# A change to a kernel

A Trainium2 kernel in raw Bass. Each change is traced through the code before it is run; then its result is given, and at the end why.

## The inputs

From the reference program:

~~~python
D_MODEL = 1024
BATCH = 1
SEQ = 256
DEPTH = 1
HEAD_DIM = 64
RWKV_HEADS = 12
RWKV_WIDTH = RWKV_HEADS * HEAD_DIM
DECAY_LORA = 64
ICLR_LORA = 64
GATE_LORA = 128
ATTN_GROUPS = ((128, 1), (512, 4), (2048, 16))
HEADS_PER_GROUP = 4
ATTN_HEADS = HEADS_PER_GROUP * len(ATTN_GROUPS)
ATTN_WIDTH = ATTN_HEADS * HEAD_DIM
ATTN_OUT_WIDTH = HEADS_PER_GROUP * HEAD_DIM
ATTN_BLOCK = 128
ROPE_THETA = 10000.0
D_FF = -(-8 * D_MODEL // (3 * 256)) * 256
SHIFT_WIDTH = 3 * RWKV_WIDTH + DECAY_LORA + ICLR_LORA + GATE_LORA
IN_WIDTH = SHIFT_WIDTH + 3 * ATTN_WIDTH + 2 * D_MODEL
NORM_EPS = 1e-6
GN_EPS = 64e-5
DEPTH_2 = 2
N_META = 16
BLOCK = 128
N_PAD = BLOCK - N_META
FOX_HEADS = 8
FOX_HEAD_DIM = D_MODEL // 16
FOX_WIDTH = FOX_HEADS * FOX_HEAD_DIM
GLA_HEADS = 4
GLA_WIDTH = D_MODEL // 2
GLA_DV = GLA_WIDTH // GLA_HEADS
GLA_DK = GLA_DV // 2
GLA_KWIDTH = GLA_HEADS * GLA_DK
GLA_GATE_RANK = 16
GLA_GATE_TEMP = 16.0
D_FF_2 = ((8 * D_MODEL // 3 + 127) // 128) * 128
def setup_inputs(seed=0):
    out = dict(first_inputs(seed))
    for name, value in second_inputs(seed + 1).items():
        if name != "x":
            out[name + "_2"] = value
    return out
def setup_inputs(seed=0):
    import zlib
    import numpy as np
    out = dict(_drawn_inputs(seed))
    spreads = {}
    factors = {'w2': 8.0,
     'lnx_b': 4.845,
     'g_gla_out_2': 11.777,
     'g_post_ffn1_2': 3.055,
     'g_pre_ffn2_2': 4.045,
     'g_post_ffn2_2': 5.836,
     'b_f_2': 46.968,
     'g_post_mix_2': 3.161}
    for name, (base, spread) in spreads.items():
        noise = np.random.default_rng([zlib.crc32(name.encode()), seed]).standard_normal(out[name].shape)
        drawn = base * np.exp(spread * noise) if base else spread * noise
        out[name] = __import__('jax').numpy.asarray(drawn.astype(out[name].dtype))
    for name, factor in factors.items():
        out[name] = (out[name] * factor).astype(out[name].dtype)
    return out
~~~

## The kernel

This version passes the check below. Parts that the changes do not touch are left out, as marked.

~~~python
from contextlib import ExitStack
import numpy as np
import concourse.bass as bass
from concourse import mybir
F32 = mybir.dt.float32
F32R = mybir.dt.float32r
ALU = mybir.AluOpType
ACT = mybir.ActivationFunctionType
AX = mybir.AxisListType.X
P = 128
D = 1024
KT = D // P
SEQ = 256
META = 16
TOK = META + SEQ
HD = 64
EPS = 1e-6
NEG = -1e30
RW = 768
RT = RW // P
SHIFT_TILES = 20
GN_EPS = 64e-5
DECAY = float(np.exp(-0.5))
# ... lines 24 to 26 left out
FT = FF // P
GROUPS = ((128, 1), (512, 4), (2048, 16))
LAYERS = 2
FOX_PAIRS = 4
# ... lines 31 to 36 stand in the diff
ADA_RING_EARLY = 2
ADA_PRELOADED = ADA_FIRST + ADA_MORE
ADA_LAST = 24 - ADA_PRELOADED
ADA_K = 16
IN1, AB, OUT, GU, DOWN = 27, 8, 4, 22, 8
assert ADA_LAST == IN1 // 2
IN1_PEELED = ADA_MORE + ADA_RING_EARLY
SINGLES, IN2 = 3, 19
IN2_GATES = 8
M_AB1 = IN1
M_OUT1 = M_AB1 + AB
M_GU1 = M_OUT1 + OUT
M_DOWN1 = M_GU1 + GU
M_LAYER = M_DOWN1 + DOWN
L_GUA, L_DOWNA = 0, GU
L_SINGLE = GU + DOWN
L_IN = L_SINGLE + SINGLES
L_AB = L_IN + IN2
L_OUT = L_AB + AB
L_GUB = L_OUT + OUT
L_DOWNB = L_GUB + GU
# ... lines 58 to 60 left out
T_FQ, T_FK, T_FV, T_GQ, T_GK, T_GV, T_GR, T_GA, T_GB = 0, 4, 8, 12, 14, 16, 20, 24, 32
def vector_table():
    at, cols = {}, 0
# ... lines 64 to 66 left out
        at[name] = (cols, n)
        cols += n
    first = cols
    for name, n in (("pre1", 8), ("post1", 8), ("pre_mix", 8), ("post_mix", 8), ("pre2", 8), ("post2", 8),
                    ("b_alpha", 2), ("b_f", 1), ("g_gla", 4)):
        at[name] = (cols, n)
# ... lines 73 to 75 left out
VEC, VEC_COLS, VEC_LAYER = vector_table()
CONST = {}
# ... lines 78 to 84 left out
def constants():
    c = np.zeros((P, CONST_COLS), np.float32)
    def put(name, a):
        at, n = CONST[name]
# ... lines 89 to 102 left out
        before, diag = q + P - k, q - k
# ... lines 104 to 125 left out
        self.half, self.par = half, par
    @classmethod
    def of(cls, m, loop=0):
# ... lines 129 to 135 left out
def section(eng, start, count, fn, loop=0, after=(None, None), unrolled=False):
# ... lines 137 to 146 left out
def allocate(k, nc, ctx):
    where = [16512]
    def at(name, shape, dt=F32, offset=None):
# ... lines 150 to 158 left out
    def chain(start, *items):
        out = []
        for name, shape, *dt in items:
            t, start = at(name, shape, dt[0] if dt else F32, offset=start)
            out.append(t)
        return out, start
# ... lines 165 to 168 left out
    k.const = fixed("const", [P, CONST_COLS])
# ... lines 170 to 173 left out
    norm_at = where[0]
# ... lines 175 to 178 left out
    k.mean_ones = fixed("mean_ones", [P, P])
# ... lines 180 to 191 left out
    (k.a_hi, k.a_lo, k.sig, k.t_ff, k.a_ff), end = chain(
        arena, ("a_hi", [P, FT, TOK], F32R), ("a_lo", [P, FT, TOK], F32R), ("sig", [P, 2, TOK]),
        ("t_ff", [P, 2, TOK]), ("a_ff", [P, 2, TOK]))
# ... lines 195 to 199 left out
    (k.ada_first,), end = chain(ada_at, ("ada_first", [P, ADA_PRELOADED, ADA_K * P]))
    k.ada_slot = k.ada_first[:, ADA_FIRST, :]
    assert h_end - 4 * KT * TOK <= ada_at and late <= ada_at + 4 * ADA_FIRST * ADA_K * P
    (k.qs, k.kz), end = chain(h_at, ("qs", [P, 3, SEQ]), ("kz", [P, 3, 2, SEQ]),)
    (k.vs, k.vz, k.s_att), end = chain(
        end, ("vs", [P, 3, SEQ]), ("vz", [P, 3, 2, 2, P]), ("s_att", [P, 2, 3, SEQ]))
# ... lines 206 to 210 left out
    (k.bon, k.gate, k.tmp), end = chain(
        qkv_at, ("bon", [P, RT, SEQ]), ("gate", [P, RT, SEQ]), ("tmp", [P, RT, SEQ]))
    assert end <= late
    (k.beta, k.kap), rest = chain(late, ("beta", [P, RT, SEQ]), ("kap", [P, RT, SEQ]))
    (k.sw, k.kk, k.reset, k.w2p, k.a2p), end2 = chain(
        h_at, ("sw", [P, RT, SEQ]), ("kk", [P, RT, SEQ]), ("reset", [P, SEQ]), ("w2p", [P, RW]), ("a2p", [P, RW]))
    (k.g2,), end2 = chain(end2, ("g2", [P, RW]))
# ... lines 218 to 248 left out
    (k.sel, k.per_head), end = chain(norm_end - 4 * (RT * 32 + SEQ), ("sel", [P, RT * 32]), ("per_head", [32, SEQ]))
    (k.spread,), _ = chain(h_end - 4 * RT * P, ("spread", [32, RT * P]))
    assert end2 <= h_end - 4 * RT * P and h_place <= h_end - 4 * RT * P
    (k.y1_hi, k.y1_lo), end = chain(arena, ("y1_hi", [P, KT, SEQ], F32R), ("y1_lo", [P, KT, SEQ], F32R))
    assert end <= arena + 4 * SHIFT_TILES * (SEQ + 1)
    (k.p2, k.y_hi, k.y_lo), mix_at = chain(
        arena, ("p2", [P, 40, TOK]), ("y_hi", [P, KT, TOK], F32R), ("y_lo", [P, KT, TOK], F32R))
    (k.small, k.wal, k.gcum), end = chain(mix_at, ("small", [P, TOK]), ("wal", [P, 256]), ("gcum", [P, 2, TOK]))
    (k.gst, k.cum, k.lf), end = chain(end, ("gst", [P, 2, 3, GLA_N]), ("cum", [P, TOK]), ("lf", [P, TOK]))
# ... lines 258 to 269 stand in the diff
        k.mix_rest, ("fstat", [P, 2, 4]), ("fy", [P, 2, TOK]))
    assert end <= top
    k.g = ({}, {})
    place, place2, place3 = h_at, norm_at, k.mix_rest
    for s in range(2):
        for name, shape in (("kz", [P, 2, TOK]), ("vt", [GLA_C, GLA_N, 2, P]), ("kt", [GLA_C, GLA_N, P]),
                            ("state", [P, P]), ("scaled", [P, 3, 2, P])):
            (k.g[s][name],), place = chain(place, (f"gla_{name}{s}", shape))
        for name, shape in (("at", [GLA_C, GLA_N, 2, GLA_C]), ("o", [P, 2, TOK])):
            (k.g[s][name],), place2 = chain(place2, (f"gla_{name}{s}", shape))
        (k.g[s]["sq"],), place3 = chain(place3, (f"gla_sq{s}", [P, 2, TOK]))
    assert place <= h_end and place2 <= norm_end and place3 <= gr_at, (place, h_end, place2, norm_end, place3, gr_at)
    k.acc = ctx.enter_context(nc.psum_tensor("acc", [P, 4, 512], F32))
    k.mb = ctx.enter_context(nc.psum_tensor("mb", [P, 4, 512], F32))
    k.stat = k.mb[:, 3, 0:TOK]
def semaphores(k, sem):
# ... lines 286 to 322 left out
    k.yl_ready = sem("yl_ready")
    k.t_ready = sem("t_ready")
# ... lines 325 to 400 left out
    k.y_ready = sem("y_ready")
# ... lines 402 to 404 left out
    k.fox_tok_evac = sem("fox_tok_evac")
# ... lines 406 to 411 left out
    k.fox_pv = sem("fox_pv")
# ... lines 413 to 418 left out
def const(k, name, rows=slice(0, P)):
    at, n = CONST[name]
    return k.const[rows, at:at + n]
def vec(k, name, t=0, layer=None, n=1, rows=slice(0, P)):
    at = VEC[name][0]
# ... lines 424 to 426 left out
def load(k, sp, par, half, dram, size):
    sp.dma_start(k.land[:, par, 0:size * P], dram).then_inc(k.landed[par], 16)
def load_section(k, sp, start, count, dram, size, loop=0):
    def one(i, p, _):
        sp.wait_ge(k.lo_ready, p.count(1))
        load(k, sp, p.par, p.half, dram(i), size)
    section(sp, start, count, one, loop)
def products_before(n):
    return n - len(ADA_TENSOR)
def load_with_ada(k, sp, d):
    def ada(n, slot, used, landed=k.ada_landed):
        sp.wait_ge(k.ada_products, products_before(used + 1))
        sp.dma_start(slot, flat(d["w_ada"], n)).then_inc(landed, 16)
    def panel(i, p):
        sp.wait_ge(k.lo_ready, p.count(1))
# ... lines 442 to 456 left out
def program_sync(k, sp, d):
    W = slice(META, TOK)
    sp.dma_start(k.vec[:, :], d["vec"]).then_inc(k.vec_loaded, 16)
    sp.dma_start(k.x[:, :, W], d["x"]).then_inc(k.x_loaded, 16)
    for i in range(ADA_PRELOADED):
        if i == ADA_FIRST - 2:
            load(k, sp, 0, None, flat(d["w_in"], 0), IN_K)
        if i == ADA_FIRST:
            load(k, sp, 1, None, flat(d["w_in"], 1), IN_K)
        sp.dma_start(k.ada_first[:, i, :], flat(d["w_ada"], i)).then_inc(k.ada_first_landed[i], 16)
    load_with_ada(k, sp, d)
    load_section(k, sp, M_AB1, AB, lambda i: flat(d["w_ab"], i), AB_K)
# ... lines 469 to 475 stand in the diff
            load_section(k, sp, M_LAYER + start, count, lambda i: flat(d[name], l * n + i + first), size, q)
        part(L_GUA, GU, "w_gu1_2", GU_K)
        part(L_DOWNA, DOWN, "w_down1_2", DOWN_K)
        part(L_SINGLE, SINGLES, "w_in_single_2", AB_K)
        part(L_IN, IN2, "w_in_2", IN_K)
        part(L_AB, AB, "w_ab_2", AB_K)
        part(L_OUT, OUT, "w_out_2", OUT_K)
        part(L_GUB, GU, "w_gu2_2", GU_K)
        part(L_DOWNB, DOWN, "w_down2_2", DOWN_K)
    sp.wait_ge(k.x_ready, KT * (2 + 3 * LAYERS))
    sp.dma_start(d["out"], k.x[:, :, W]).then_inc(k.stored, 16)
    sp.wait_ge(k.stored, 16)
def split_hi(k, act, p, size):
    for par in (0, 1):
# ... lines 490 to 492 left out
    k.nc.scalar.activation(k.w_hi[:, p.par, 0:size * P], k.land[:, p.par, 0:size * P],
                           ACT.Copy).then_inc(k.hi_ready, 1)
def split_lo(k, dve, p, size):
    dve.wait_ge(k.hi_ready, p.count(1))
    k.nc.vector.tensor_tensor(k.w_lo[:, p.par, 0:size * P], k.land[:, p.par, 0:size * P],
                              k.w_hi[:, p.par, 0:size * P].bitcast(F32), ALU.subtract).then_inc(k.lo_ready, 1)
# ... lines 499 to 504 left out
def tile_mm(k, out, par, tile, hi, lo, start, stop):
    c = slice(tile * P, (tile + 1) * P)
    mm = k.nc.tensor.matmul
    mm(out, k.w_hi[:, par, c], hi, start=start, stop=False)
    mm(out, k.w_hi[:, par, c], lo, start=False, stop=False)
    return mm(out, k.w_lo[:, par, c], hi, start=False, stop=stop)
def pe_project(k, pe, start, count, tiles, W, loop=0, ada=False, ready=None):
    n = W.stop - W.start
    def one(i, p, _):
        panel_begin(k, pe, p)
        for o in range(tiles):
            for t in range(KT):
                last = tile_mm(k, k.acc[:, 2 * p.par + o, 0:n], p.par, o * KT + t, k.h_hi[:, t, W],
                               k.h_lo[:, t, W], t == 0, t == KT - 1)
        last.then_inc(k.panel_done, 1)
        if ada and p.par == 1:
            ada_n = p.half + (ADA_PRELOADED - 1)
            pe_ada(k, pe, ada_n, 1, products_before(ada_n + 1))
    peeled = 0
    if ready is not None:
        p = Panel.of(start, loop)
        panel_begin(k, pe, p)
        for t in range(KT):
            pe.wait_ge(ready[0], ready[1] + (t + 1))
            for o in range(tiles):
                last = tile_mm(k, k.acc[:, 2 * p.par + o, 0:n], p.par, o * KT + t, k.h_hi[:, t, W],
                               k.h_lo[:, t, W], t == 0, t == KT - 1)
        last.then_inc(k.panel_done, 1)
        peeled = 1
    section(pe, start + peeled, count - peeled, one, loop)
# ... lines 535 to 550 left out
def pe_ada(k, pe, n, slot, products):
    pe.wait_ge(k.ada_products, products)
    for o in range(2):
        last = k.nc.tensor.matmul(k.mb[:, 2, bass.ds(n * 2 + o, 1)], k.sq_post[:, 2 * slot, o * P:(o + 1) * P],
                                  k.mean_ones[:, 0:1], start=True, stop=True)
    last.then_inc(k.ada_done, 1)
# ... lines 557 to 586 left out
def pe_down(k, pe, start, W, first, loop=0):
# ... lines 588 to 590 left out
    for t in range(FT):
        pe.wait_ge(k.al_ready, first + (t + 1))
        last = tile_mm(k, k.acc[:, 2 * p.par, 0:n], p.par, t, k.a_hi[:, t, W], k.a_lo[:, t, W],
                       t == 0, t == FT - 1)
    last.then_inc(k.panel_done, 1)
    def one(i, p, _):
        panel_begin(k, pe, p)
        for t in range(FT):
            last = tile_mm(k, k.acc[:, 2 * p.par, 0:n], p.par, t, k.a_hi[:, t, W], k.a_lo[:, t, W],
# ... lines 600 to 611 stand in the diff
def pe_stat(k, pe, i, W):
    pe.wait_ge(k.sums_ready, i + 1)
    k.nc.tensor.matmul(k.mb[:, 3, 0:W.stop - W.start], k.mean_ones[:, :], k.ssum[:, W],
                       start=True, stop=True).then_inc(k.stat_done, 1)
def act_post_root(k, act, i, W):
    act.wait_ge(k.stat_done, i + 1)
    act_root(k, W)
# ... lines 619 to 625 left out
def act_pre_sums(k, act, i, W, updates=None):
    for t in range(KT):
        if updates is not None:
            act.wait_ge(k.x_ready, updates * KT + (t + 1))
# ... lines 630 to 633 left out
def act_pre(k, act, i, W, shift=None, updates=None):
    act_pre_sums(k, act, i, W, updates)
    act_pre_split(k, act, i, W, shift)
def act_pre_split(k, act, i, W, shift=None):
# ... lines 638 to 644 left out
def dve_pre(k, dve, i, W, gain, shift=None):
    dve_rstd(k, dve, i * 2, W)
    dve_pre_apply(k, dve, i, W, gain, shift)
def dve_pre_apply(k, dve, i, W, gain, shift=None):
# ... lines 649 to 670 left out
def act_products(k, act, i, start, tiles, W, size, nxt, loop=0):
    n = W.stop - W.start
    def one(t, p, ahead_size):
        act.wait_ge(k.panel_done, p.count(3))
        for o in range(tiles):
            k.nc.scalar.activation(k.sq_post[:, 2 * p.par + o, W], k.acc[:, 2 * p.par + o, 0:n],
                                   ACT.Square).then_inc(k.sq_post_ready, 1)
        ahead(split_hi, k, act, p, ahead_size, size)
    section(act, start, KT // tiles, one, loop, nxt)
def dve_products(k, dve, i, start, tiles, W, size, nxt, loop=0):
    n = W.stop - W.start
    v = k.nc.vector
    def one(idx, p, ahead_size):
        dve.wait_ge(k.panel_done, p.count(3))
        for o in range(tiles):
            t = idx * tiles + o
            f = k.f[:, bass.ds(t, 1), W].rearrange("p a n -> p (a n)")
            dve.wait_ge(k.sq_post_ready, i * KT + (t + 1))
            v.tensor_copy(f, k.acc[:, 2 * p.par + o, 0:n])
            r = v.tensor_tensor(k.ssum[:, W], k.ssum[:, W], k.sq_post[:, 2 * p.par + o, W], ALU.add)
            if o == tiles - 1:
                r.then_inc(k.acc_free, 1)
            dve.drain()
        ahead(split_lo, k, dve, p, ahead_size, size)
    section(dve, start, KT // tiles, one, loop, (nxt[0], None))
def dve_post(k, dve, i, W, gain, late=None, loop=0):
    v = k.nc.vector
    v.drain().then_inc(k.sums_ready, 1)
    dve_rstd(k, dve, i * 2 + 1, W)
    for t in range(0, KT, 2):
        for u in (t, t + 1):
            v.scalar_tensor_tensor(k.f[:, u, W], k.f[:, u, W], gain(u), k.rstd[:, W], ALU.mult, ALU.mult)
        dve.drain()
        for u in (t, t + 1):
            v.tensor_tensor(k.x[:, u, W], k.x[:, u, W], k.f[:, u, W], ALU.add).then_inc(k.x_ready, 1)
    v.memset(k.ssum[:, :], 0.0)
    if late is not None:
        split_lo(k, dve, Panel.of(late[0], loop), late[1])
    dve.drain()
def act_gate_up(k, act, i, start, W, nxt, loop=0):
    n = W.stop - W.start
    def one(t, p, ahead_size):
        act.wait_ge(k.panel_done, p.count(3))
        k.nc.scalar.activation(k.sig[:, p.par, W], k.acc[:, 2 * p.par, 0:n], ACT.Sigmoid).then_inc(k.sig_ready, 1)
        ahead(split_hi, k, act, p, ahead_size, GU_K)
        act.wait_ge(k.acc_free, p.count(3))
        k.nc.scalar.activation(k.a_hi[:, bass.ds(t, 1), W].rearrange("p a n -> p (a n)"), k.a_ff[:, p.par, W],
                               ACT.Copy).then_inc(k.ah_ready, 1)
    section(act, start, GU, one, loop, nxt)
def dve_gate_up(k, dve, i, start, W, nxt, loop=0):
    n = W.stop - W.start
    v = k.nc.vector
    def one(t, p, ahead_size):
# ... lines 724 to 732 left out
        v.tensor_tensor(k.a_lo[:, a, W].rearrange("p a n -> p (a n)"), k.a_ff[:, p.par, W],
                        k.a_hi[:, a, W].rearrange("p a n -> p (a n)").bitcast(F32),
                        ALU.subtract).then_inc(k.al_ready, 1)
    section(dve, start, GU, one, loop, nxt)
def act_ffn(k, act, i, gu, down, post, W, nxt, loop=0):
    act_gate_up(k, act, i, gu, W, (DOWN_K, DOWN_K), loop)
    act_products(k, act, post, down, 1, W, DOWN_K, nxt, loop)
    act_post_root(k, act, post, W)
def dve_ffn(k, dve, i, gu, down, post, W, gain, nxt, loop=0):
    dve_gate_up(k, dve, i, gu, W, (DOWN_K, DOWN_K), loop)
    dve_products(k, dve, post, down, 1, W, DOWN_K, nxt, loop)
    late = None if nxt[1] is None else (down + DOWN + 1, nxt[1])
    dve_post(k, dve, post, W, gain, late, loop)
def pe_ffn(k, pe, i, pre, gu, down, W, loop=0):
    pe_pre(k, pe, pre, W)
    pe_project(k, pe, gu, GU, 2, W, loop, ready=(k.hl_ready, pre * KT))
    pe_down(k, pe, down, W, i * FT, loop)
    pe_stat(k, pe, pre, W)
def act_ahead_only(k, act, start, count, size, nxt, loop=0):
    section(act, start, count, lambda t, p, s: ahead(split_hi, k, act, p, s, size), loop, nxt)
def act_copy_out(k, act, start, count, tiles, dst, n, size, nxt, loop=0, signal=None):
    def one(i, p, ahead_size):
        ahead(split_hi, k, act, p, ahead_size, size)
        act.wait_ge(k.panel_done, p.count(3))
        k.nc.scalar.activation(dst(i), k.acc[:, 2 * p.par:2 * p.par + tiles, 0:n], ACT.Copy).then_inc(k.acc_free, 1)
# ... lines 758 to 760 left out
def dve_copy_out(k, dve, start, count, tiles, dst, n, size, nxt, loop=0, signal=None):
    def one(i, p, ahead_size):
        dve.wait_ge(k.panel_done, p.count(3))
        k.nc.vector.tensor_copy(dst(i), k.acc[:, 2 * p.par:2 * p.par + tiles, 0:n]).then_inc(k.acc_free, 1)
# ... lines 765 to 768 left out
def dve_merge(k, dve, i, start, n, ga, gb, W, nxt, loop=0):
    v = k.nc.vector
    def one(t, p, ahead_size):
        dve.wait_ge(k.panel_done, p.count(3))
        v.tensor_tensor(k.upd[:, 0, 0:n], ga(t), k.acc[:, 2 * p.par, 0:n], ALU.mult)
        v.tensor_tensor(k.upd[:, 1, 0:n], gb(t), k.acc[:, 2 * p.par + 1, 0:n], ALU.mult).then_inc(k.acc_free, 1)
        dve.drain()
        v.tensor_tensor(k.sq_post[:, p.par, 0:n], k.upd[:, 0, 0:n], k.upd[:, 1, 0:n],
                        ALU.add).then_inc(k.merged, 1)
        ahead(split_lo, k, dve, p, ahead_size, AB_K)
        dve.drain()
        dve.wait_ge(k.yh_ready, i * KT + (t + 1))
        a = bass.ds(t, 1)
        v.tensor_tensor(k.h_lo[:, a, W].rearrange("p a n -> p (a n)"), k.sq_post[:, p.par, 0:n],
                        k.h_hi[:, a, W].rearrange("p a n -> p (a n)").bitcast(F32),
                        ALU.subtract).then_inc(k.yl_ready, 1)
    section(dve, start, AB, one, loop, nxt)
def act_merge(k, act, i, start, n, W, nxt, loop=0):
    def one(t, p, ahead_size):
        ahead(split_hi, k, act, p, ahead_size, AB_K)
        act.wait_ge(k.merged, i * KT + (t + 1))
        k.nc.scalar.activation(k.h_hi[:, bass.ds(t, 1), W].rearrange("p a n -> p (a n)"),
                               k.sq_post[:, p.par, 0:n], ACT.Copy).then_inc(k.yh_ready, 1)
    section(act, start, AB, one, loop, nxt)
def tile(a, i, cols=slice(None), rows=slice(0, P)):
    return a[rows, bass.ds(i, 1), cols].rearrange("p a n -> p (a n)")
def over(a, n, axis=1):
    return a.unsqueeze(axis).broadcast_to([a.shape[0], n, a.shape[1]])
HALVES = (slice(0, HD), slice(HD, P))
def att_transposed(k, h, i, n):
    if i < 4:
        bank, at = (k.mb[:, 0, :], k.acc[:, 3, :])[h], i * P
    else:
        bank, at = k.mb[:, 3, :], (2 * h + i - 4) * P
# ... lines 803 to 893 left out
def dve_att(k, dve):
# ... lines 895 to 897 left out
    with dve.Fori(0, 2) as hp:
# ... lines 899 to 933 left out
        v.tensor_copy(tile(k.yb_keep, hp), k.acc[:, 0, 0:SEQ]).then_inc(k.pv_evac, 1)
# ... lines 935 to 946 left out
def pool_rwkv(k, pool, d):
# ... lines 948 to 956 left out
    g.memset(k.reset[:, 0:SEQ:CHUNK], 0.0).then_inc(k.t_ready, 1)
def pe_pair_sums(k, pe, ready, src, done):
    pe.wait_ge(ready, 1)
    s = src[:, :, :].rearrange("p t n -> p (t n)")
    for b in range(3):
        last = k.nc.tensor.matmul(k.mb[:, b, :], const(k, "pair_ones"), s[:, b * 512:(b + 1) * 512],
                                  start=True, stop=True)
    last.then_inc(done, 1)
def pe_head_sums(k, pe, ready, src, done):
    pe.wait_ge(ready, 1)
    for c in range(RT):
        last = k.nc.tensor.matmul(k.acc[0:32, 3, 0:SEQ], k.sel[:, c * 32:(c + 1) * 32], src[:, c, :],
                                  start=c == 0, stop=c == RT - 1)
    last.then_inc(done, 1)
def pe_head_spread(k, pe, ready, done):
    pe.wait_ge(ready, 1)
    for c in range(RT):
        last = k.nc.tensor.matmul(k.acc[:, c // 2, (c % 2) * SEQ:(c % 2 + 1) * SEQ],
                                  k.spread[:, c * P:(c + 1) * P], k.per_head[:, :], start=True, stop=True)
# ... lines 976 to 978 left out
def pe_rwkv_prep(k, pe):
# ... lines 980 to 992 left out
    pe.wait_ge(k.lora_evac, RT)
    pe_pair_sums(k, pe, k.bon_in, k.c1, k.bon_sum)
def act_rwkv_prep(k, act):
# ... lines 996 to 998 left out
        last = a(k.tmp[:, t, :], k.p_in[:, T_K + t, x], ACT.Square, scale=vec(k, "k_k", t))
# ... lines 1000 to 1004 left out
    a(k.per_head[:, :], k.acc[0:32, 3, 0:SEQ], ACT.Sqrt).then_inc(k.kk_root, 1)
    a(k.p_in[:, T_G, x], k.p_in[:, T_G, x], ACT.Sigmoid).then_inc(k.wg_ready, 1)
    for c in range(RT):
# ... lines 1008 to 1011 left out
        a(k.gate[:, c, :], k.mb[:, b + 1, 0:SEQ], ACT.Copy).then_inc(k.lora_evac, 1)
# ... lines 1013 to 1016 left out
def dve_rwkv_prep(k, dve):
# ... lines 1018 to 1026 left out
    dve.wait_ge(k.lora_evac, RT)
    dve.wait_ge(k.t_ready, 1)
# ... lines 1029 to 1033 left out
    tt(sw, c1, sw, ALU.subtract).then_inc(k.c_ready, 1)
# ... lines 1035 to 1046 left out
        last = v.scalar_tensor_tensor(k.c1[:, t, :], k.p_in[:, T_R + t, x], vec(k, "r_k", t), k.kap[:, t, :],
                                      ALU.mult, ALU.mult)
# ... lines 1049 to 1069 left out
        last = engine.memset(k.m[s][name][:, :, :], 0.0)
# ... lines 1071 to 1084 left out
ROUNDS = 6
def pe_rwkv_pairs(k, pe):
# ... lines 1087 to 1093 left out
    with pe.Fori(0, RT // 2) as j:
# ... lines 1095 to 1120 left out
        for r in range(ROUNDS):
            for s in STREAMS:
# ... lines 1123 to 1128 left out
                for c in range(NCH):
                    if r < ROUNDS - 1:
                        mm(bank[:, 0, c_(c, half)], m["xt_bd"][:, c, :], m["x_st"][:, c, :], start=True, stop=True)
                    lo = half if r == ROUNDS - 1 else 0
                    hi = half if r == 0 else P
# ... lines 1134 to 1323 left out
def act_rwkv_out(k, act):
    a = k.nc.scalar.activation
    act.wait_ge(k.y_evac, RT + 2)
    prologue(split_hi, k, act, M_AB1, AB_K)
    act.wait_ge(k.gn_sum, 2)
    a(k.per_head[:, :], k.acc[0:32, 3, 0:SEQ], ACT.Sqrt, bias=k.eps[0:32, 1:2],
      scale=1.0 / HD).then_inc(k.gn_root, 1)
    act.wait_ge(k.gn_norm, 1)
    for t in range(RT):
        last = a(k.c1[:, t, :], k.c1[:, t, :], ACT.Identity, bias=vec(k, "lnx_b", t), scale=vec(k, "lnx_w", t))
# ... lines 1334 to 1336 left out
    a(k.y1_hi[:, RT:KT, :], k.yb_keep[:, :, :], ACT.Copy).then_inc(k.gn_root, 1)
def dve_rwkv_out(k, dve):
# ... lines 1339 to 1352 left out
    tt(c4, c4, three_banks(k.acc), ALU.mult).then_inc(k.gn_norm, 1)
# ... lines 1354 to 1366 left out
        last = k.nc.tensor.matmul(k.mb[:, t, 0:TOK], k.wal[:, t * P:(t + 1) * P], k.small[:, :], start=True, stop=True)
# ... lines 1368 to 1392 left out
def dve_gates2_step(k, dve, l, step):
# ... lines 1394 to 1415 left out
    elif step == 5:
        for t in range(2):
            g = k.gcum[:, t, :].rearrange("p (n c) -> p n c", n=GLA_N)
            mid = g[:, :, GLA_C // 2:GLA_C // 2 + 1]
            v.tensor_tensor(k.e2[:, t, :].rearrange("p (n c) -> p n c", n=GLA_N), g,
                            mid.broadcast_to([P, GLA_N, GLA_C]), ALU.subtract)
            v.tensor_copy(k.gst[:, t, 0, :], mid.rearrange("p n c -> p (n c)"))
            v.tensor_copy(k.gst[:, t, 1, :], g[:, :, GLA_C - 1:GLA_C].rearrange("p n c -> p (n c)"))
            v.tensor_tensor(k.gst[:, t, 2, :], g[:, :, GLA_C - 1:GLA_C].rearrange("p n c -> p (n c)"),
                            mid.rearrange("p n c -> p (n c)"), ALU.subtract)
# ... lines 1426 to 1448 stand in the diff
def dve_branch_gates(k, dve, l, start, loop):
    def one(i, p, ahead_size):
# ... lines 1451 to 1459 stand in the diff
    pool.drain()
# ... lines 1461 to 1475 stand in the diff
            out = k.mb[:, h, 0:hi]
            nc.tensor.matmul(out, k.p2[:, T_FQ + i, lo:lo + P], k.fkz[:, i % 2, h, 0:hi], start=True, stop=False)
            nc.tensor.matmul(out, k.minus8[:, :], k.cumz[:, i * 2 + h, 0:hi],
# ... lines 1479 to 1485 stand in the diff
            pe.wait_ge(k.fox_norm, fox_nth(l, q, h))
            settle(k, pe)
            tr = (k.mb[:, 2, :], k.acc[:, 2, :])[h]
            for c in range(b + 1):
                clo, chi = BLOCKS[c]
# ... lines 1491 to 1502 stand in the diff
            settle(k, pe)
            for c in range(b + 1):
                clo, chi = BLOCKS[c]
                last = nc.tensor.matmul(k.acc[:, i % 2, lo:hi], k.fvz[0:chi - clo, i % 2, c, h, :],
                                        k.fpt[0:chi - clo, h, c, 0:n],
                                        start=(h == 0 and c == 0), stop=(h == 1 and c == b))
# ... lines 1509 to 1514 stand in the diff
        last.then_inc(k.fox_copy, 1)
    def values(i):
        act.wait_ge(k.fox_tok, l * FOX_PAIRS + (i + 1))
        for h in range(2):
            src = k.mb[:, 3, 0:3 * P].rearrange("p (c n) -> p c n", c=3)[:, :, HALVES[h]]
            a(k.fvz[0:META, i % 2, 0, h, HALVES[h]], src[0:META, 0], ACT.Copy)
            last = a(k.fvz[:, i % 2, 1:3, h, HALVES[h]], src[:, 1:3], ACT.Copy)
# ... lines 1522 to 1531 stand in the diff
            act.wait_ge(k.max_ready, fox_nth(l, q, h) + 8)
            if q > 0:
# ... lines 1534 to 1540 stand in the diff
            if q > 0:
                act.wait_ge(k.fox_pv, fox_nth(l, q - 1, h))
            tr = (k.mb[:, 2, :], k.acc[:, 2, :])[h]
            for c in range(b + 1):
                clo, chi = BLOCKS[c]
                last = a(k.fpt[0:chi - clo, h, c, 0:n], tr[0:chi - clo, c * P:c * P + n], ACT.Copy)
# ... lines 1547 to 1565 stand in the diff
        for h in range(2):
            dve.wait_ge(k.fox_sc, fox_nth(l, q, h))
            v.scalar_tensor_tensor(k.fs[0:n, h, 0:hi], k.mb[0:n, h, 0:hi], HD ** -0.5, mask[0:n, at:at + hi],
# ... lines 1569 to 1575 stand in the diff
            v.reciprocal(k.fstat[0:n, h, 2:3], k.fstat[0:n, h, 1:2])
# ... lines 1577 to 1583 stand in the diff
    output_lo(FOX_PAIRS - 1)
def pool_gla(k, pool):
    for s in STREAMS:
        k.nc.gpsimd.memset(k.g[s]["kz"][:, :, :], 0.0)
        k.nc.gpsimd.memset(k.g[s]["scaled"][:, :, :, :], 0.0).then_inc(k.gla_zero, 1)
def gla_chunk(n):
    return slice(n * GLA_C, (n + 1) * GLA_C)
def pe_gla(k, pe, l):
    nc = k.nc
    mm = nc.tensor.matmul
    ident = const(k, "ident")
# ... lines 1595 to 1634 left out
def act_gla(k, act, l):
# ... lines 1636 to 1660 left out
        last = a(k.g[s]["sq"][:, :, :], banks[s][:, 0:2, 0:TOK], ACT.Sqrt, bias=k.eps[:, 0:1], scale=float(D) / P)
        last.then_inc(k.gla_root, 1)
    for s in STREAMS:
        act.wait_ge(k.wh_y, nth(l, 1, 0, s))
        at = 4 + 2 * s
        a(k.y_hi[:, at:at + 2, :], k.g[s]["o"][:, :, :], ACT.Copy).then_inc(k.gyh_ready, 1)
def dve_gla(k, dve, l):
# ... lines 1668 to 1675 left out
            last = v.tensor_tensor(k.g[s]["at"][:, :, h, :],
                                   banks[s][0:GLA_C, 3 - h, 0:TOK].rearrange("p (n c) -> p n c", n=GLA_N),
                                   over(gm, GLA_N), ALU.mult)
# ... lines 1679 to 1701 left out
    for s in STREAMS:
# ... lines 1703 to 1710 left out
        v.tensor_tensor(o[:, :, :], o[:, :, :], k.gr_[:, 2 * s:2 * s + 2, :], ALU.mult).then_inc(k.wh_y, 1)
    dve.drain()
    for s in STREAMS:
        at = 4 + 2 * s
# ... lines 1715 to 1722 stand in the diff
    pe.sem_inc(k.panel_done, 2)
    pe.sem_inc(k.p_tr, 2)
    pe.sem_inc(k.pv_done, 2)
    pe.wait_ge(k.const_ready, 1)
    pe_pre(k, pe, 0, W1)
    pe.wait_ge(k.csig, 2)
    for i in range(ADA_FIRST // 2):
# ... lines 1730 to 1740 stand in the diff
    stage_end(k, pe, 2)
    pe_rwkv_prep(k, pe)
    stage_end(k, pe, 3)
# ... lines 1744 to 1771 stand in the diff
def program_scalar(k, act, d):
    nc = k.nc
    act.wait_ge(k.vec_loaded, 16)
# ... lines 1775 to 1777 left out
    act_pre_sums(k, act, 0, W1)
    prologue(split_hi, k, act, 0, IN_K)
    act_pre_split(k, act, 0, W1, lambda t: k.mod[:, t:t + 1])
# ... lines 1781 to 1795 left out
    stage_end(k, act, 4)
    act_merge(k, act, 0, M_AB1, SEQ, W1, (OUT_K, OUT_K))
    act_products(k, act, 0, M_OUT1, 2, W1, OUT_K, (GU_K, GU_K))
# ... lines 1799 to 1805 stand in the diff
        act_ffn(k, act, l * 2 + 1, M_LAYER + L_GUA, M_LAYER + L_DOWNA, l * 3 + 2, W2, (AB_K, AB_K), loop)
# ... lines 1807 to 1824 stand in the diff
    dve.sem_inc(k.acc_free, 2)
    dve.sem_inc(k.sq_used, 2)
    dve.sem_inc(k.pv_evac, 1)
# ... lines 1828 to 1833 left out
    v.tensor_scalar(k.csil_mean[:, :], k.csil[:, :], 1.0 / D, None, ALU.mult).then_inc(k.csig, 1)
# ... lines 1835 to 1847 left out
    dve.wait_ge(k.ada_done, ADA_FIRST + 2)
# ... lines 1849 to 1866 left out
    stage_end(k, dve, 4)
    dve_merge(k, dve, 0, M_AB1, SEQ, lambda t: tile(k.gates, t), lambda t: tile(k.gates, t + 8), W1, (OUT_K, OUT_K))
    dve_products(k, dve, 0, M_OUT1, 2, W1, OUT_K, (GU_K, GU_K))
# ... lines 1870 to 1876 stand in the diff
        prologue(split_lo, k, dve, M_LAYER, GU_K, loop)
        dve_pre(k, dve, l * 3 + 2, W2, gain("pre1"))
        dve_ffn(k, dve, l * 2 + 1, M_LAYER + L_GUA, M_LAYER + L_DOWNA, l * 3 + 2, W2, gain("post1"),
                (AB_K, AB_K), loop)
        dve_pre(k, dve, l * 3 + 3, W2, gain("pre_mix"))
        def single(i):
            return k.small[:, :].unsqueeze(1) if i == 0 else k.p2[:, i - 1:i, :]
        dve_copy_out(k, dve, M_LAYER + L_SINGLE, SINGLES, 1, single, TOK, AB_K, (IN_K, IN_K), loop)
        dve_copy_out(k, dve, M_LAYER + L_IN, IN2 - IN2_GATES, 2, lambda i: k.p2[:, bass.ds(i * 2 + 2, 2), :], TOK,
                     IN_K, (IN_K, IN_K), loop)
        dve.drain()
        dve_branch_gates(k, dve, l, M_LAYER + L_IN + IN2 - IN2_GATES, loop)
        stage_end(k, dve, l * 4 + 5)
        stage_end(k, dve, l * 4 + 6)
        dve_fox(k, dve, l)
# ... lines 1892 to 1903 stand in the diff
    g.memset(k.mean_ones[:, :], 1.0 / D)
    g.memset(k.eps[:, 0:1], EPS)
    g.memset(k.eps[:, 1:2], GN_EPS).then_inc(k.const_ready, 1)
    pool.wait_ge(k.ada_done, ADA_FIRST + 2)
    pool.dma_start(k.x[:, :, 0:META], d["meta"]).then_inc(k.meta_loaded, 16)
    pool.dma_start(k.const[:, :], d["const"]).then_inc(k.const_loaded, 16)
# ... lines 1910 to 1914 left out
    pool_rwkv(k, pool, d)
    stage_end(k, pool, 3)
    rwkv_zero(k, g, 0, ZEROED_LATE[:ZEROED_BY_POOL])
# ... lines 1918 to 1924 stand in the diff
        stage_end(k, pool, l * 4 + 6)
        stage_end(k, pool, l * 4 + 7)
        pool_gla(k, pool)
# ... lines 1928 to 1957 left out
def lay_out(x):
# ... lines 1959 to 1963 left out
    def put(name, a, layer=0):
        at, n = VEC[name]
# ... lines 1966 to 2026 left out
~~~

## The check

Each version is built for the chip and then run in the instruction-level simulator with its race detector on. The run must end, and the outputs must be finite and agree with the reference within bounds. A version can fail by a data race, a semaphore race, a deadlock, NaN or inf, wrong values, a read of memory that it has not written, or a refusal by the build. The simulator fills memory that was never written with NaN and refuses most reads of bytes that still belong to an earlier tile.

## Change 1, to the kernel above

~~~diff
--- before.py
+++ after.py
@@ -31,6 +31,7 @@
 GLA_C = 68
 GLA_N = TOK // GLA_C
 BLOCKS = ((0, 16), (16, 144), (144, 272))
+CUM_HI, CUM_LO, CUM_ROWS = slice(0, 8), slice(32, 40), 40
 GU_K, DOWN_K, IN_K, AB_K, OUT_K = 16, FT, 16, 8, 16
 ADA_FIRST, ADA_MORE = 8, 3
 ADA_TENSOR = (1, 3, 5, 7)
@@ -258,12 +259,12 @@
     k.mix_rest = end
     (k.e1, k.e2), end = chain(end, ("e1", [P, 2, TOK]), ("e2", [P, 2, TOK]))
     gr_at = end
-    (k.minus8, k.gr_), end = chain(end, ("minus8", [8, P]), ("gr_", [P, 4, TOK]))
+    (k.minus8, k.gr_), end = chain(end, ("minus8", [CUM_ROWS, P], F32R), ("gr_", [P, 4, TOK]))
     assert end <= top, (end, top)
     (k.fkz, k.fvz, k.fs, k.fp, k.fpt), end = chain(
         h_at, ("fkz", [P, 2, 2, TOK]), ("fvz", [P, 2, 3, 2, P]),
         ("fs", [P, 2, TOK]), ("fp", [P, 2, TOK]), ("fpt", [P, 2, 3, P]))
-    (k.cumz,), end2 = chain(norm_at, ("cumz", [8, 8, TOK]))
+    (k.cumz,), end2 = chain(norm_at, ("cumz", [CUM_ROWS, 8, TOK], F32R))
     assert end2 <= norm_end
     assert end <= h_end, (end, h_end)
     (k.fstat, k.fy), end = chain(
@@ -469,7 +470,7 @@
     load_section(k, sp, M_OUT1, OUT, lambda i: flat(d["w_out"], i), OUT_K)
     load_section(k, sp, M_GU1, GU, lambda i: flat(d["w_gu"], i), GU_K)
     load_section(k, sp, M_DOWN1, DOWN, lambda i: flat(d["w_down"], i), DOWN_K)
-    with sp.Fori(0, LAYERS) as l:
+    for l in range(LAYERS):
         q = l * (L_PANELS // 2)
         def part(start, count, name, size, each=None, first=0):
             n = count if each is None else each
@@ -600,12 +601,13 @@
                            t == 0, t == FT - 1)
         last.then_inc(k.panel_done, 1)
     section(pe, start + 1, DOWN - 1, one, loop)
-def pe_branches(k, pe, start, n, y_hi, y_lo, first, loop=0):
+def pe_branches(k, pe, start, W, y_hi, y_lo, first, loop=0):
+    n = W.stop - W.start
     def one(i, p, _):
         panel_begin(k, pe, p)
         for t in range(KT):
             b = int(t >= first)
-            last = tile_mm(k, k.acc[:, 2 * p.par + b, 0:n], p.par, t, y_hi[:, t, 0:n], y_lo[:, t, 0:n],
+            last = tile_mm(k, k.acc[:, 2 * p.par + b, 0:n], p.par, t, y_hi[:, t, W], y_lo[:, t, W],
                            t in (0, first), t in (first - 1, KT - 1))
         last.then_inc(k.panel_done, 1)
     section(pe, start, AB, one, loop)
@@ -1426,23 +1428,33 @@
         dve.drain()
         v.tensor_scalar(k.e2[:, :, :], k.e2[:, :, :], 80.0 * 16, -80.0 * 16, ALU.min, ALU.max).then_inc(k.gz_ready, 1)
     elif step == 6:
-        eye = const(k, "eye8", slice(0, 8))
-        v.memset(k.minus8[:, :], -float(HD) ** 0.5)
-        v.tensor_tensor(k.cumz[:, :, :], over(k.cum[0:8, :], 8), eye.unsqueeze(2).broadcast_to([8, 8, TOK]),
-                        ALU.mult)
+        eye = const(k, "eye8", slice(0, 8)).unsqueeze(2).broadcast_to([8, 8, TOK])
+        v.tensor_scalar(k.minus8[:, :], k.mean_ones[0:CUM_ROWS, :], -float(HD) ** 0.5 * D, None, ALU.mult)
+        v.memset(k.cumz[:, :, :].bitcast(F32), 0.0)
+        dve.drain()
+        v.tensor_copy(k.cumz[CUM_HI, 0, :], k.cum[0:8, :])
+        dve.drain()
+        hi, lo = (k.gcum[0:8, i, :] for i in range(2))
+        v.tensor_copy(hi, k.cumz[CUM_HI, 0, :].bitcast(F32))
+        dve.drain()
+        v.tensor_tensor(lo, k.cum[0:8, :], hi, ALU.subtract)
+        v.tensor_tensor(k.cumz[CUM_HI], over(hi, 8), eye, ALU.mult)
+        dve.drain()
+        v.tensor_tensor(k.cumz[CUM_LO], over(lo, 8), eye, ALU.mult)
     elif step == 7:
         dve.wait_ge(k.gexp_ready, l + 1)
         q, kk = k.p2[:, T_GQ:T_GQ + 2, :], k.p2[:, T_GK:T_GK + 2, :]
         v.scalar_tensor_tensor(q, q, HD ** -0.5, k.e1[:, :, :], ALU.mult, ALU.mult)
         v.tensor_tensor(kk, kk, k.e2[:, :, :], ALU.mult)
-def act_branch_gates(k, act, l, start, loop):
+def act_branch_gates(k, act, l, start, W, loop):
+    n = W.stop - W.start
     def one(i, p, ahead_size):
         ahead(split_hi, k, act, p, ahead_size, IN_K)
         if i == 0:
             act.wait_ge(k.acc_free, p.count(2))
         act.wait_ge(k.panel_done, p.count(3))
         at = T_GA + 2 * i
-        k.nc.scalar.activation(k.p2[:, at:at + 2, :], k.acc[:, 2 * p.par:2 * p.par + 2, 0:TOK],
+        k.nc.scalar.activation(k.p2[:, at:at + 2, W], k.acc[:, 2 * p.par:2 * p.par + 2, 0:n],
                                ACT.Sigmoid).then_inc(k.acc_free, 1)
         act_gates2_step(k, act, l, i)
     section(act, start, IN2_GATES, one, loop, (AB_K, AB_K), unrolled=True)
@@ -1451,9 +1463,16 @@
         ahead(split_lo, k, dve, p, ahead_size, IN_K)
         dve_gates2_step(k, dve, l, i)
     section(dve, start, IN2_GATES, one, loop, (AB_K, AB_K), unrolled=True)
-FOX_STEPS = [(i, b) for i in range(FOX_PAIRS) for b in range(3)]
+W1 = slice(META, TOK)
+W2 = slice(0, TOK)
+def mixed_columns(l):
+    return W2 if l + 1 < LAYERS else W1
+def fox_steps(l):
+    first = 0 if l + 1 < LAYERS else 1
+    return [(i, b) for i in range(FOX_PAIRS) for b in range(first, 3)], first
+FOX_MOST = 3 * FOX_PAIRS
 def fox_nth(l, q, h):
-    return l * (2 * len(FOX_STEPS)) + (2 * q + h + 1)
+    return l * (2 * FOX_MOST) + (2 * q + h + 1)
 def pool_fox(k, pool):
     k.nc.gpsimd.memset(k.fkz[:, :, :, :], 0.0)
     k.nc.gpsimd.memset(k.fvz[:, :, :, :, :], 0.0)
@@ -1461,15 +1480,16 @@
 def pe_fox(k, pe, l):
     nc = k.nc
     ident = const(k, "ident")
+    steps, first = fox_steps(l)
     def token_major(i):
         for b, (lo, hi) in enumerate(BLOCKS):
             last = nc.tensor.transpose(k.mb[0:hi - lo, 3, b * P:(b + 1) * P], k.p2[:, T_FV + i, lo:hi], ident)
         last.then_inc(k.fox_tok, 1)
     def scores(q):
-        i, b = FOX_STEPS[q]
+        i, b = steps[q]
         lo, hi = BLOCKS[b]
         for h in range(2):
-            if b == 0:
+            if b == first:
                 pe.wait_ge(k.fox_copy, l * FOX_PAIRS + (i + 1))
             if q > 0:
                 pe.wait_ge(k.fox_masked, fox_nth(l, q - 1, h))
@@ -1479,7 +1499,7 @@
                              start=False, stop=True).then_inc(k.fox_sc, 1)
     token_major(0)
     scores(0)
-    for q, (i, b) in enumerate(FOX_STEPS):
+    for q, (i, b) in enumerate(steps):
         lo, hi = BLOCKS[b]
         n = hi - lo
         for h in range(2):
@@ -1491,12 +1511,12 @@
                 last = nc.tensor.transpose(tr[0:chi - clo, c * P:c * P + n], k.fp[0:n, h, clo:chi],
                                            ident[0:n, 0:n])
             last.then_inc(k.fox_tr, 1)
-        if q + 1 < len(FOX_STEPS):
+        if q + 1 < len(steps):
             scores(q + 1)
+        pe.wait_ge(k.fox_tok_evac, l * FOX_PAIRS + (i + 1))
         if b == 1 and i + 1 < FOX_PAIRS:
             token_major(i + 1)
-        pe.wait_ge(k.fox_tok_evac, l * FOX_PAIRS + (i + 1))
-        if b == 0 and i > 1:
+        if b == first and i > 1:
             pe.wait_ge(k.t_ready, l * FOX_PAIRS + i)
         for h in range(2):
             pe.wait_ge(k.fox_pt, fox_nth(l, q, h))
@@ -1509,6 +1529,8 @@
             last.then_inc(k.fox_pv, 1)
 def act_fox(k, act, l):
     a = k.nc.scalar.activation
+    steps, first = fox_steps(l)
+    W = mixed_columns(l)
     def keys(i):
         for h, rows in enumerate(HALVES):
             last = a(k.fkz[rows, i % 2, h, :], k.p2[rows, T_FK + i, :], ACT.Copy)
@@ -1522,10 +1544,10 @@
         last.then_inc(k.fox_tok_evac, 1)
     def output(i):
         act.wait_ge(k.t_ready, l * FOX_PAIRS + (i + 2))
-        a(k.y_hi[:, i, :], k.fy[:, i % 2, :], ACT.Copy).then_inc(k.y_ready, 1)
+        a(k.y_hi[:, i, W], k.fy[:, i % 2, W], ACT.Copy).then_inc(k.y_ready, 1)
     keys(0)
     values(0)
-    for q, (i, b) in enumerate(FOX_STEPS):
+    for q, (i, b) in enumerate(steps):
         lo, hi = BLOCKS[b]
         n = hi - lo
         for h in range(2):
@@ -1534,7 +1556,7 @@
                 act.wait_ge(k.fox_tr, fox_nth(l, q - 1, h))
             a(k.fp[0:n, h, 0:hi], k.fs[0:n, h, 0:hi], ACT.Exp, bias=k.fstat[0:n, h, 0:1],
               accum_out=k.fstat[0:n, h, 1:2]).then_inc(k.fox_p, 1)
-        if b == 0 and i + 1 < FOX_PAIRS:
+        if b == first and i + 1 < FOX_PAIRS:
             keys(i + 1)
         for h in range(2):
             act.wait_ge(k.fox_tr, fox_nth(l, q, h))
@@ -1547,19 +1569,21 @@
             last.then_inc(k.fox_pt, 1)
         if b == 1 and i + 1 < FOX_PAIRS:
             values(i + 1)
-        if b == 0 and i > 0:
+        if b == first and i > 0:
             output(i - 1)
     output(FOX_PAIRS - 1)
 def dve_fox(k, dve, l):
     v = k.nc.vector
     mask = const(k, "mask_fox")
+    steps, first = fox_steps(l)
+    W = mixed_columns(l)
     def output(i):
-        dve.wait_ge(k.fox_pv, fox_nth(l, 3 * i + 2, 1))
-        v.tensor_copy(k.fy[:, i % 2, :], k.acc[:, i % 2, 0:TOK]).then_inc(k.t_ready, 1)
+        dve.wait_ge(k.fox_pv, fox_nth(l, steps.index((i, 2)), 1))
+        v.tensor_copy(k.fy[:, i % 2, W], k.acc[:, i % 2, W]).then_inc(k.t_ready, 1)
     def output_lo(i):
         dve.wait_ge(k.y_ready, l * FOX_PAIRS + (i + 1))
-        v.tensor_tensor(k.y_lo[:, i, :], k.fy[:, i % 2, :], k.y_hi[:, i, :].bitcast(F32), ALU.subtract)
-    for q, (i, b) in enumerate(FOX_STEPS):
+        v.tensor_tensor(k.y_lo[:, i, W], k.fy[:, i % 2, W], k.y_hi[:, i, W].bitcast(F32), ALU.subtract)
+    for q, (i, b) in enumerate(steps):
         lo, hi = BLOCKS[b]
         n = hi - lo
         at = (TOK - P) - lo
@@ -1569,7 +1593,7 @@
                                    ALU.mult, ALU.add).then_inc(k.fox_masked, 1)
             dve.drain()
             v.tensor_reduce(k.fstat[0:n, h, 0:1], k.fs[0:n, h, 0:hi], AX, ALU.max, negate=True).then_inc(k.max_ready, 1)
-        if b == 0 and i > 0:
+        if b == first and i > 0:
             output(i - 1)
         for h in range(2):
             dve.wait_ge(k.fox_p, fox_nth(l, q, h))
@@ -1577,7 +1601,7 @@
             dve.drain()
             v.tensor_scalar(k.fp[0:n, h, 0:hi], k.fp[0:n, h, 0:hi], k.fstat[0:n, h, 2:3], None,
                             ALU.mult).then_inc(k.fox_norm, 1)
-        if b == 1 and i > 0:
+        if b == first + 1 and i > 0:
             output_lo(i - 1)
     output(FOX_PAIRS - 1)
     dve.drain()
@@ -1715,8 +1739,6 @@
         dve.wait_ge(k.gyh_ready, nth(l, 1, 0, s))
         v.tensor_tensor(k.y_lo[:, at:at + 2, :], k.g[s]["o"][:, :, :], k.y_hi[:, at:at + 2, :].bitcast(F32),
                         ALU.subtract)
-W1 = slice(META, TOK)
-W2 = slice(0, TOK)
 def program_tensor(k, pe):
     pe.sem_inc(k.ada_done, 2)
     pe.sem_inc(k.tok_mm, 8)
@@ -1730,11 +1752,12 @@
         pe_ada_whole(k, pe, ADA_TENSOR[i])
         pe_ada(k, pe, 2 * i, i % 2, i + 1)
     pe_project(k, pe, 0, 1, 2, W1, ready=(k.hl_ready, 0))
-    for i in range(1, IN1_PEELED):
+    for i in range(1, IN1_PEELED + 2):
         pe_project(k, pe, i, 1, 2, W1)
-        n = ADA_FIRST + i - 1
-        pe_ada(k, pe, n, i % 2, products_before(n + 1))
-    pe_project(k, pe, IN1_PEELED, IN1 - IN1_PEELED, 2, W1, ada=True)
+        if i > 1:
+            n = ADA_FIRST + i - 2
+            pe_ada(k, pe, n, (i - 1) % 2, products_before(n + 1))
+    pe_project(k, pe, IN1_PEELED + 2, IN1 - IN1_PEELED - 2, 2, W1, ada=True)
     pe_ada(k, pe, ADA_PRELOADED + ADA_LAST - 1, 1, products_before(ADA_PRELOADED + ADA_LAST))
     stage_end(k, pe, 1)
     pe_att(k, pe)
@@ -1744,28 +1767,29 @@
     pe_rwkv_pairs(k, pe)
     pe_rwkv_out(k, pe)
     stage_end(k, pe, 4)
-    pe_branches(k, pe, M_AB1, SEQ, k.y1_hi, k.y1_lo, RT)
+    pe_branches(k, pe, M_AB1, slice(0, SEQ), k.y1_hi, k.y1_lo, RT)
     pe_project(k, pe, M_OUT1, OUT, 2, W1, ready=(k.yl_ready, 0))
     pe_stat(k, pe, 0, W1)
     pe_ffn(k, pe, 0, 1, M_GU1, M_DOWN1, W1)
-    with pe.Fori(0, LAYERS) as l:
+    for l in range(LAYERS):
+        W = mixed_columns(l)
         loop = l * (L_PANELS // 2)
         pe_ffn(k, pe, l * 2 + 1, l * 3 + 2, M_LAYER + L_GUA, M_LAYER + L_DOWNA, W2, loop)
         pe_pre(k, pe, l * 3 + 3, W2)
         pe_project(k, pe, M_LAYER + L_SINGLE, SINGLES, 1, W2, loop, ready=(k.hl_ready, (l * 3 + 3) * KT))
         pe_project(k, pe, M_LAYER + L_IN, IN2 - IN2_GATES, 2, W2, loop)
         pe_gates2(k, pe, l)
-        pe_project(k, pe, M_LAYER + L_IN + IN2 - IN2_GATES, IN2_GATES, 2, W2, loop)
+        pe_project(k, pe, M_LAYER + L_IN + IN2 - IN2_GATES, IN2_GATES, 2, W, loop)
         stage_end(k, pe, l * 4 + 5)
         stage_end(k, pe, l * 4 + 6)
         pe_fox(k, pe, l)
         stage_end(k, pe, l * 4 + 7)
         pe_gla(k, pe, l)
         stage_end(k, pe, l * 4 + 8)
-        pe_branches(k, pe, M_LAYER + L_AB, TOK, k.y_hi, k.y_lo, 4, loop)
-        pe_project(k, pe, M_LAYER + L_OUT, OUT, 2, W2, loop, ready=(k.yl_ready, (l + 1) * KT))
-        pe_stat(k, pe, l * 3 + 3, W2)
-        pe_ffn(k, pe, l * 2 + 2, l * 3 + 4, M_LAYER + L_GUB, M_LAYER + L_DOWNB, W2, loop)
+        pe_branches(k, pe, M_LAYER + L_AB, W, k.y_hi, k.y_lo, 4, loop)
+        pe_project(k, pe, M_LAYER + L_OUT, OUT, 2, W, loop, ready=(k.yl_ready, (l + 1) * KT))
+        pe_stat(k, pe, l * 3 + 3, W)
+        pe_ffn(k, pe, l * 2 + 2, l * 3 + 4, M_LAYER + L_GUB, M_LAYER + L_DOWNB, W, loop)
 def prologue(fn, k, eng, start, size, loop=0):
     for b in range(2):
         fn(k, eng, Panel.of(start + b, loop), size)
@@ -1799,7 +1823,8 @@
     act_post_root(k, act, 0, W1)
     act_pre(k, act, 1, W1, lambda t: k.mod[:, 24 + t:25 + t], updates=0)
     act_ffn(k, act, 0, M_GU1, M_DOWN1, 1, W1, (None, None))
-    with act.Fori(0, LAYERS) as l:
+    for l in range(LAYERS):
+        W = mixed_columns(l)
         loop = l * (L_PANELS // 2)
         prologue(split_hi, k, act, M_LAYER, GU_K, loop)
         act_pre(k, act, l * 3 + 2, W2, updates=l * 3 + 1)
@@ -1807,18 +1832,18 @@
         act_pre(k, act, l * 3 + 3, W2, updates=l * 3 + 2)
         act_ahead_only(k, act, M_LAYER + L_SINGLE, SINGLES, AB_K, (IN_K, IN_K), loop)
         act_ahead_only(k, act, M_LAYER + L_IN, IN2 - IN2_GATES, IN_K, (IN_K, IN_K), loop)
-        act_branch_gates(k, act, l, M_LAYER + L_IN + IN2 - IN2_GATES, loop)
+        act_branch_gates(k, act, l, M_LAYER + L_IN + IN2 - IN2_GATES, W, loop)
         stage_end(k, act, l * 4 + 5)
         stage_end(k, act, l * 4 + 6)
         act_fox(k, act, l)
         stage_end(k, act, l * 4 + 7)
         act_gla(k, act, l)
         stage_end(k, act, l * 4 + 8)
-        act_merge(k, act, l + 1, M_LAYER + L_AB, TOK, W2, (OUT_K, OUT_K), loop)
-        act_products(k, act, l * 3 + 3, M_LAYER + L_OUT, 2, W2, OUT_K, (GU_K, GU_K), loop)
-        act_post_root(k, act, l * 3 + 3, W2)
-        act_pre(k, act, l * 3 + 4, W2, updates=l * 3 + 3)
-        act_ffn(k, act, l * 2 + 2, M_LAYER + L_GUB, M_LAYER + L_DOWNB, l * 3 + 4, W2, (None, None), loop)
+        act_merge(k, act, l + 1, M_LAYER + L_AB, W.stop - W.start, W, (OUT_K, OUT_K), loop)
+        act_products(k, act, l * 3 + 3, M_LAYER + L_OUT, 2, W, OUT_K, (GU_K, GU_K), loop)
+        act_post_root(k, act, l * 3 + 3, W)
+        act_pre(k, act, l * 3 + 4, W, updates=l * 3 + 3)
+        act_ffn(k, act, l * 2 + 2, M_LAYER + L_GUB, M_LAYER + L_DOWNB, l * 3 + 4, W, (None, None), loop)
 def program_vector(k, dve):
     v = k.nc.vector
     dve.sem_inc(k.lo_ready, 2)
@@ -1870,7 +1895,8 @@
     dve_post(k, dve, 0, W1, lambda t: k.fold[:, 1, t:t + 1], (M_GU1 + 1, GU_K))
     dve_pre(k, dve, 1, W1, lambda t: k.fold[:, 2, t:t + 1], lambda t: k.mod[:, 24 + t:25 + t])
     dve_ffn(k, dve, 0, M_GU1, M_DOWN1, 1, W1, lambda t: k.fold[:, 3, t:t + 1], (None, None))
-    with dve.Fori(0, LAYERS) as l:
+    for l in range(LAYERS):
+        W = mixed_columns(l)
         loop = l * (L_PANELS // 2)
         def gain(name):
             return lambda t: vec(k, name, t, l)
@@ -1892,12 +1918,12 @@
         stage_end(k, dve, l * 4 + 7)
         dve_gla(k, dve, l)
         stage_end(k, dve, l * 4 + 8)
-        dve_merge(k, dve, l + 1, M_LAYER + L_AB, TOK, lambda t: tile(k.p2, t + T_GA), lambda t: tile(k.p2, t + T_GB),
-                  W2, (OUT_K, OUT_K), loop)
-        dve_products(k, dve, l * 3 + 3, M_LAYER + L_OUT, 2, W2, OUT_K, (GU_K, GU_K), loop)
-        dve_post(k, dve, l * 3 + 3, W2, gain("post_mix"), (M_LAYER + L_GUB + 1, GU_K), loop)
-        dve_pre(k, dve, l * 3 + 4, W2, gain("pre2"))
-        dve_ffn(k, dve, l * 2 + 2, M_LAYER + L_GUB, M_LAYER + L_DOWNB, l * 3 + 4, W2, gain("post2"),
+        dve_merge(k, dve, l + 1, M_LAYER + L_AB, W.stop - W.start, lambda t: tile(k.p2, t + T_GA, W),
+                  lambda t: tile(k.p2, t + T_GB, W), W, (OUT_K, OUT_K), loop)
+        dve_products(k, dve, l * 3 + 3, M_LAYER + L_OUT, 2, W, OUT_K, (GU_K, GU_K), loop)
+        dve_post(k, dve, l * 3 + 3, W, gain("post_mix"), (M_LAYER + L_GUB + 1, GU_K), loop)
+        dve_pre(k, dve, l * 3 + 4, W, gain("pre2"))
+        dve_ffn(k, dve, l * 2 + 2, M_LAYER + L_GUB, M_LAYER + L_DOWNB, l * 3 + 4, W, gain("post2"),
                 (None, None), loop)
 def program_gpsimd(k, pool, d):
     g = k.nc.gpsimd
@@ -1918,7 +1944,7 @@
     pool.drain()
     pool_rwkv_pairs(k, pool)
     stage_end(k, pool, 4)
-    with pool.Fori(0, LAYERS) as l:
+    for l in range(LAYERS):
         pool.dma_start(k.wal[:, :], flat(d["wal"], l)).then_inc(k.dec_in, 16)
         stage_end(k, pool, l * 4 + 5)
         pool_fox(k, pool)
~~~

### Trace

1. Hunks in order.
 - `CUM_HI`, `CUM_LO`, `CUM_ROWS`: row slices 0:8 and 32:40, 40 rows.
 - `minus8`, `cumz`: 40 rows instead of 8, F32R; column bytes unchanged.
 - Sync, tensor, scalar, vector and pool programs: `Fori(0, LAYERS)` becomes a Python loop.
 - `pe_branches`: takes a column slice `W`.
 - Gate step 6: splits `cum` into a rounded high part and a rest, with `gcum[0:8]` as scratch.
 - `act_branch_gates`: columns `W`.
 - Fox: `fox_steps(l)` drops block 0 in layer 1; `first` replaces 0; the `fox_tok_evac` wait moves ahead of `token_major`.
 - First input projection: `pe_ada` runs one panel later for the peeled panels.
 - Layer tails (branches, merge, out, second FFN): `W` = 16:272 in layer 1.

2. Space. `cumz` is 8*272*4 = 8704 bytes per partition before and after, and `minus8` is 512. Partition count does not move the chain, so every `assert` keeps its numbers.

3. Step 6, values. `mean_ones` was set by `g.memset(k.mean_ones[:, :], 1.0 / D)`; times -8*1024 gives exactly -8 in 40 rows. `cumz` is zeroed whole, then drained. Row 0:8 of slot 0 gets `cum` rounded to F32R; drain; `hi` copies it; drain; `lo = cum - hi`. The next instruction multiplies `hi` by `eye`, and `hi` has already been drained. Then a drain, and `lo` times `eye` goes to rows 32:40. Rows 8:31 stay zero, so the 40-row matmul gives -8*(hi+lo) for the chosen head. No row of the contraction is unwritten.

4. Step 6, legality. Both inputs of the `CUM_LO` product start at partition 0; only the output starts at 32. The Trainium skill's quadrant rule on two Vector inputs concerns inputs, so it is not met. Both matmul operands are now F32R together. Is `memset` through `.bitcast(F32)` accepted for bytes later read as F32R? Zero is the same pattern in both, and every nonzero value is written by an instruction with an F32R output. No printed check decides more; this remains a small build risk.

5. Does anyone still need `gcum` when step 6 overwrites rows 0:8? Printed step 5 copies what it takes from `gcum` into `e2` and `gst`, on the same engine, with a `dve.drain()` and then `gz_ready`. The scalar side of those steps is left out. Step 7 uses only `e1`, `e2` and `p2`.

6. Could the 32 extra rows of `cumz` hit live data under `norm_at`? The old rows already occupied the same columns, and the norm buffers shown as users (`sq_post`, `upd`) take all 128 partitions; a live one there would already have lost rows 0:8. The exact placement is left out. Readiness for the tensor engine comes through `stage_end` after the gates, as the code is laid out.

7. The ada shift. `IN1_PEELED` is 3+2 = 5. Old: panel i=1..4 gave n=8..11 in slots 1,0,1,0; panel 5 gave `half`+10 = 12, slot 1. New: i=1 gives none; i=2..6 give n=8..12 with slot (i-1)%2 = 1,0,1,0,1. The section starts at panel 7, half 3, n=13, and panel 25 gives 22; the closing call is 23. Each n occurs once, in its old slot.

8. Does the delay make a cycle? A product in slot s must follow `pe_ada` for n-2, which now comes after panel n-2-6 instead of n-2-7. For n=10 that is after panel 2. The weight split looks two panels ahead, so panel 2 needs only the split done when panel 0 is finished. The producer's exact wait is left out; on the printed lookahead, one panel of delay fits.

9. Python loop. `l` becomes an integer; `Panel.of(m, loop)`, `bass.ds(t, 1)` and `flat(d, i)` are already called with plain integers for the first layer (`load_section(k, sp, M_AB1, ...)`). The semaphore thresholds have the same numbers.

10. Fox counts. Layer 0: 12 steps, `fox_nth` 1..24. Layer 1: base 24, 8 steps, 25..40. No layer follows, so the unused numbers 41..48 are never awaited. `max_ready` keeps its +8.

11. Fox, layer 1, steps (0,1),(0,2),(1,1),...,(3,2). At q=0 the tensor engine waits `fox_tok_evac` 4+1, raised by `values(0)`, then does `token_major(1)` into bank 3. Formerly the wait was met at b=0; with b=1 first, the moved line now precedes the overwrite. `values(1)` follows `fox_pt` on ACT and waits `fox_tok` 6, given by that `token_major(1)`. No cycle. At (1,1) the tensor engine waits `fox_tok_evac` 6, given at (0,1).

12. Double buffers. `values(i+1)` overwrites `fvz` read last by (i-1,2), which is q-1 when b=1 is first; `act.wait_ge(k.fox_pv, fox_nth(l, q - 1, h))` for both h orders that. `keys(i+1)` overwrites `fkz` read by scores (i-1,2); ACT has passed `max_ready` of q, which follows `fox_sc` of q, and matmuls complete in program order by the Trainium skill's TensorE page.

13. Output. `t_ready` holds 1 from `pool_rwkv`. DVE `output(i-1)` at (i,first) waits `fox_pv` at `steps.index((i-1, 2))`: 1, 3, 5, and 7 at the end. For i=2 the tensor engine waits `t_ready` l*4+2, i.e. output 0 evacuated before `acc[:, 0]` is rewritten. DVE reaches output 0 at (1,1), earlier. `output_lo(i-1)` at b=2 waits `y_ready` l*4+i, which ACT gives at the end of (i,1). `fy` is then free two pairs later.

14. Unwritten columns. In layer 1, `acc[:, i%2, 0:16]`, `fy[..., 0:16]` and the fox rows of `y_hi` there go unproduced; `v.tensor_copy(k.fy[:, i % 2, W], k.acc[:, i % 2, W])`, the `y_lo` line and `pe_branches` all use 16:272. The keys, values and scores still cover 0:272, so the meta tokens remain attended to.

15. Tail widths. Gates write `p2[:, at:at+2, W]` from `acc[..., 0:256]`; `dve_merge` reads `tile(k.p2, t + T_GA, W)`, 256 columns against `acc[:, ..., 0:n]`. `h_hi`/`h_lo` go to `W`, and OUT, stat, post and FFN read `W`. The store takes `k.x[:, :, W]` with 16:272, so the missing meta update never reaches the output. Signal counts per tile are independent of `W`, so `x_ready` still ends at KT*8.

16. Weighing. No fault was found. The riskiest new access is `token_major(i + 1)` over bank 3 at the first step of a pair, closed by the moved `pe.wait_ge(k.fox_tok_evac, l * FOX_PAIRS + (i + 1))`. What remains is the F32-written zeros under an F32R operand and the left-out ada producer waits. The forecast is that the version passes.

Verdict before the run: it passes the check (chance of passing: 82 in 100).

### Result

The version passed the check. It also gave the right result on a Trainium2 chip.

## Why change 1 passed

A near version deadlocked:

~~~text
DeadlockException: Deadlock detected!
simulate(): machine quiescent with 9 timeline(s) still parked — deadlock:
  Core 0: DVE waits for PE, PE waits for DVE.
  The program has branches, so an instruction said to be still to come may never run.
  Core 0: DVE is stuck at I-12004 (TensorScalarPtr, kernel.py:544): ada_done (Sem115) is 14 and must be >= 15. PE I-1501 (Matmult, kernel.py:555) would add 1, but comes 3 instructions after I-15309, where PE is stuck; 2 more instructions would add to it.
[cut]
~~~

From that version to this one:

~~~diff
--- before.py
+++ after.py
@@ -1753,10 +1753,10 @@
         pe_ada(k, pe, 2 * i, i % 2, i + 1)
     pe_project(k, pe, 0, 1, 2, W1, ready=(k.hl_ready, 0))
-    for i in range(1, IN1_PEELED + 1):
+    for i in range(1, IN1_PEELED + 2):
         pe_project(k, pe, i, 1, 2, W1)
         if i > 1:
             n = ADA_FIRST + i - 2
             pe_ada(k, pe, n, (i - 1) % 2, products_before(n + 1))
-    pe_project(k, pe, IN1_PEELED + 1, IN1 - IN1_PEELED - 1, 2, W1, ada=True)
+    pe_project(k, pe, IN1_PEELED + 2, IN1 - IN1_PEELED - 2, 2, W1, ada=True)
     pe_ada(k, pe, ADA_PRELOADED + ADA_LAST - 1, 1, products_before(ADA_PRELOADED + ADA_LAST))
     stage_end(k, pe, 1)
~~~

The easiest place to break is the numbering of `pe_ada` where the peeled panels meet the section. The rule comes from the code: inside the section a call is made only `if ada and p.par == 1`, with `ada_n = p.half + (ADA_PRELOADED - 1)`, that is half + 10. Here `range(1, IN1_PEELED + 2)` covers panels 1 to 6. With `n = ADA_FIRST + i - 2`, i = 2 to 6 gives n = 8 to 12. The section starts at panel 7, half 3, n = 13, so no number is lost.

The near version peeled panels 1 to 5, giving n = 8 to 11, and started its section at panel 6. Panel 6 has par 0 and makes no call; panel 7 again takes n = 13. Nothing issued n = 12. `ada_done` starts at 2, reaches 10 after the first eight (the vector program waits for `ADA_FIRST + 2`), and 14 after four more. The message says it "is 14 and must be >= 15", and names DVE and PE waiting on each other. Which PE wait I-15309 is, the message does not say; it is likely the `ada_products` wait of the next `pe_ada`. The Vector line named is left out.

The trace in hindsight. The forecast was right. Step 7 decided it: it counted n = 8 to 12, then 13 at panel 7, with 22 at panel 25 and 23 at the closing call. A recount gives the same numbers. One step is false in part: step 8 says that a product in a slot must follow `pe_ada` for n-2, but n = 12, every call in the section and the closing call all use slot 1, so from n = 13 on a product must follow the call for n-1. Its conclusion still held. Step 16 named `token_major(i + 1)` as the riskiest access; that wait is in place, but the near version's failure lies in the numbering of step 7. Step 8 rested on left-out producer waits and a guess about the lookahead, and steps 5 and 6 also met left-out lines. The pass settles these for the simulator, and settles step 4's doubt about zeros written as F32 under F32R operands: the build accepted them. The result also states a right answer on a Trainium2 chip.

To carry over. When calls are shifted between a peeled loop and a section that issues them only on odd panels, list every index across the joint and check that each appears exactly once, with the section's first panel of the right parity.
